# A change to a kernel

A Trainium2 kernel in raw Bass. Each change is traced through the code before it is run; then its result is given, and at the end why.

## The inputs

From the reference program:

~~~python
D_MODEL = 1024
BATCH = 1
SEQ = 512
DEPTH = 2
DEC_BATCH = 8
DEC_SEQ = 8
PAST_LEN = 2048
PAGE_SIZE = 128
N_META = 16
MLA_HEADS = 8
MLA_Q_RANK = 256
MLA_KV_RANK = 128
MLA_NOPE = 64
MLA_ROPE = 32
MLA_V = 64
MLA_SCALE = (MLA_NOPE + MLA_ROPE) ** -0.5
ROPE_THETA = 10000.0
Q_BLOCK = 128
GLA_HEADS = 4
GLA_DK = 32
GLA_DV = 64
GLA_GATE_RANK = 16
GLA_TAU = 16.0
ML_HEADS = 4
ML_DH = 64
ML_WIDTH = ML_HEADS * ML_DH
CONV_W = 4
CHUNK = 64
MIX_WIDTH = MLA_HEADS * MLA_V + GLA_HEADS * GLA_DV + ML_WIDTH
N_EXPERTS = 16
N_GROUPS = 4
E_PER_GROUP = N_EXPERTS // N_GROUPS
TOP_K = 2
D_EXPERT = 256
ALPHA = (2 * DEPTH) ** 0.25
BETA = (8 * DEPTH) ** -0.25
LN_EPS = 1e-5
RMS_EPS = 1e-6
IN_SIZES = (MLA_Q_RANK, MLA_KV_RANK, MLA_ROPE,
            GLA_HEADS * GLA_DK, GLA_HEADS * GLA_DK, GLA_HEADS * GLA_DV, GLA_GATE_RANK, GLA_HEADS * GLA_DV,
            ML_WIDTH, ML_WIDTH, ML_HEADS, ML_HEADS, ML_WIDTH)
D_IN = sum(IN_SIZES)
~~~

The reference program's inputs, by name, type and shape:

~~~text
x_prompt: float32 [1, 512, 1024]
x_sample: float32 [8, 8, 1024]
cache_kv_latent: float32 [2, 160, 128, 128]
cache_k_rope: float32 [2, 160, 128, 32]
state_gla: float32 [2, 8, 4, 32, 64]
state_mlstm_C: float32 [2, 8, 4, 64, 64]
state_mlstm_n: float32 [2, 8, 4, 64]
state_mlstm_m: float32 [2, 8, 4]
state_mlstm_conv: float32 [2, 8, 3, 256]
page_table: int32 [8, 16]
meta_tokens: float32 [16, 1024]
ln_in_g: float32 [1024]
ln_in_b: float32 [1024]
w_in: float32 [2, 1024, 1976]
mla_q_norm: float32 [2, 256]
mla_w_uq: float32 [2, 256, 768]
mla_kv_norm: float32 [2, 128]
mla_w_ukv: float32 [2, 128, 1024]
gla_w_a: float32 [2, 16, 128]
gla_b_a: float32 [2, 128]
gla_norm: float32 [2, 64]
ml_conv_w: float32 [2, 4, 256]
ml_conv_b: float32 [2, 256]
ml_w_q: float32 [2, 4, 64, 64]
ml_w_k: float32 [2, 4, 64, 64]
ml_b_i: float32 [2, 4]
ml_b_f: float32 [2, 4]
ml_norm: float32 [2, 256]
ml_skip: float32 [2, 256]
w_out: float32 [2, 1024, 1024]
ln1_g: float32 [2, 1024]
ln1_b: float32 [2, 1024]
ln2_g: float32 [2, 1024]
ln2_b: float32 [2, 1024]
router_w: float32 [1024, 16]
router_bias: float32 [16]
moe_w_gate: float32 [2, 16, 1024, 256]
moe_w_up: float32 [2, 16, 1024, 256]
moe_w_down: float32 [2, 16, 256, 1024]
~~~

## The kernel

This version passes the check below. Parts that the changes do not touch are left out, as marked.

~~~python
from contextlib import ExitStack
import numpy as np
import concourse.bass as bass
from concourse import mybir
F32 = mybir.dt.float32
I32 = mybir.dt.int32
BF16 = mybir.dt.bfloat16
ALU = mybir.AluOpType
ACT = mybir.ActivationFunctionType
AX = mybir.AxisListType
P = 128
D = 1024
KD = D // P
DEPTH = 2
# ... lines 15 to 17 left out
T = TP + NSEQ * TS
HALF = T // 2
TT = -(-T // P)
LAST = T - (TT - 1) * P
# ... lines 22 to 37 left out
E = 16
F = 256
ALPHA = float((2 * DEPTH) ** 0.25)
# ... lines 41 to 48 left out
SH = [slice(0, HALF), slice(HALF, T)]
COL = dict(cq=0, ckv=256, kr=384, gq=416, gk=544, gv=672, ga=928, gr=944, mu=1200, mv=1456, mi=1712, mo=1720)
CHUNKS = [("mu", 0), ("mu", 1), ("gq", 0), ("gk", 0), ("gv", 0), ("gv", 1), ("mv", 0), ("mv", 1),
          ("gr", 0), ("gr", 1), ("mo", 0), ("mo", 1), ("cq", 0), ("cq", 1), ("ckv", 0)]
# ... lines 53 to 58 stand in the diff
VROW, _n = {}, 0
for _k, _w in VEC:
    VROW[_k] = _n
    _n += DEPTH * _w
# ... lines 63 to 66 left out
def shape_constants():
# ... lines 68 to 73 left out
        full = np.zeros((P, a.shape[1]), f)
# ... lines 75 to 79 left out
    put("ones", np.ones((P, P)))
# ... lines 81 to 119 left out
def build(nc, I, O, at, ncols):
    with ExitStack() as ctx:
        def sb(name, shape, dt=F32):
            return ctx.enter_context(nc.sbuf_tensor(name, shape, dt))[tuple(slice(None) for _ in shape)]
        sems = {}
        def S(name):
            if name not in sems:
                sems[name] = ctx.enter_context(nc.semaphore(name))
            return sems[name]
        const = sb("const", [P, ncols])
        def cst(name, rows=P):
            a, w = at[name]
            return const[0:rows, a:a + w]
        ident, ones, block = cst("ident"), cst("ones"), cst("block")
# ... lines 134 to 142 left out
        routerw = sb("routerw", [P, KD, E])
        rbias = sb("rbias", [P, E])
        xT = sb("xT", [P, KD, T])
        zT = sb("zT", [P, KD, T])
        mix = sb("mix", [P, KD, T])
        wslot = sb("wslot", [P, NSLOT, KD, P])
        lnr = sb("lnr", [P, T])
        OVN = 28900
        over = sb("over", [P, OVN])
        ps = ctx.enter_context(nc.psum_tensor("ps", [P, 8, 512], F32))
        def col(name, l, k=0):
            r = VROW[name] + (l * VW[name] if name in VW else 0) + k
            return vec[:, r:r + 1]
# ... lines 156 to 158 left out
            def get(self, *dims):
                w = int(np.prod(dims))
                v = over[:, self.n:self.n + w]
                self.n += w
                assert self.n <= OVN, self.n
                if len(dims) == 2:
                    v = v.rearrange("p (a b) -> p a b", b=dims[1])
                elif len(dims) == 3:
                    v = v.rearrange("p (a b c) -> p a b c", b=dims[1], c=dims[2])
                elif len(dims) == 4:
                    v = v.rearrange("p (a b c d) -> p a b c d", b=dims[1], c=dims[2], d=dims[3])
                return v
        zflat = zT.rearrange("p a b -> p (a b)")
        mflat = mix.rearrange("p a b -> p (a b)")
        def tok(t, rows=P, cols=slice(0, D)):
            v = zflat[0:rows, t * D:(t + 1) * D] if t < 4 else mflat[0:rows, 0:D]
            return v[:, cols]
        def rows_of(t):
            return P if t < TT - 1 else LAST
# ... lines 178 to 242 left out
        qra = over[:, pq0:pq0 + 2 * T].rearrange("p (a b) -> p a b", b=T)
# ... lines 244 to 250 left out
        qrb = over[:, att.n - 2 * T:att.n].rearrange("p (a b) -> p a b", b=T)
        kgs = [kg0, zT.rearrange("p a b -> p (a b)")[:, 0:2 * KEYS_ROW * LAT].rearrange("p (s k) -> p s k", s=2)]
# ... lines 253 to 261 left out
        kro = lnr
        kT = kTr.get(2, PAST)
        assert kTr.n <= pq0
        krT = vt.rearrange("p a b -> p (a b)")[:, 0:2 * 512].rearrange("p (s k) -> p s k", s=2)
# ... lines 266 to 273 stand in the diff
        yt = moe.get(2, D)
        lnrow = moe.get(2, D)
        lists = Area(0)
        lists.n = moe.n - 2 * D - 2 * D
# ... lines 278 to 282 left out
        assert lists.n <= moe.n - 2 * D
        hot = xgT.rearrange("p a k n -> p (a k n)")[:, 0:2 * TT * P].rearrange("p (x t n) -> p x t n", x=2, t=TT)
        yg = over[:, 0:2 * TT * D].rearrange("p (a b) -> p a b", b=D)
        assert 2 * TT * D <= 2 * KD * 2 * F + 2 * 2 * D
        sc, sel, r3, r4 = (moe.get(TT, E) for _ in range(4))
        r12 = moe.get(2, TT, E)
        gs, gf, gn = (moe.get(TT, 4) for _ in range(3))
        gmax = moe.get(TT)
        gate = moe.get(2, TT)
        slotf = moe.get(2, TT)
# ... lines 293 to 298 stand in the diff
        bnst = sb("bnst", [P, TT, 2, 6])
        bnag = sb("bnag", [P, TT, 2])
        rstd = sb("rstd", [P, TT])
        shift = sb("shift", [P, TT])
        x_rows = nc.dram_tensor("x_rows", [T, D], F32, kind="Internal").ap()
        y_rows = nc.dram_tensor("y_rows", [NTILE * P, D], F32, kind="Internal").ap()
        def projection(j):
            name, part = CHUNKS[j]
            return dict(cq=cq, gv=gv, gr=gr, mv=mv, mo=mo)[name][:, part, :] if name not in ("ckv", "gq", "gk") \
                else dict(ckv=ckv, gq=gq, gk=gk)[name]
        def late_halves(c):
            n = 2 * (len(CHUNKS) - EARLY)
# ... lines 311 to 317 left out
        rel_sem = {"A": S("released_by_scalar"), "D": S("released_by_vector")}
        filled = S("bank_filled")
        def full(eng, key):
            eng.wait_ge(filled, index[key] + 1)
        def bank(key):
            return ps[:, index[key] % 8, :]
        def rel(ins, key, who):
            assert plan[index[key]] == who, key
            ins.then_inc(rel_sem[who], 1)
# ... lines 327 to 329 left out
            eng.drain().then_inc(S("stage_ended"), 1)
            eng.wait_ge(S("stage_ended"), 5 * barriers[name])
        def fetches(l, e):
# ... lines 333 to 339 stand in the diff
            mm = nc.tensor.matmul
            waited = {}
            def wait(name, v):
                pe.wait_ge(S(name), v)
# ... lines 344 to 349 left out
            def group(key, consumer):
                g = len(plan)
                plan.append(consumer)
                index[key] = g
                if g >= 8:
                    released(g - 8)
                return ps[:, g % 8, :]
            def drained(key):
                released(index[key])
            def done(ins):
# ... lines 360 to 377 stand in the diff
            done(tr(b[:, 0:P], vecrows[:, :], P))
            def to_features(n):
                wait("rows_normed", n + 1)
                wait("odd_rows_normed", n + 1)
                for k in range(KD):
                    for x in range(2):
                        b = group(("xin", n, k, x), "DA"[k % 2])
                        for t in ((0, 1, 2, 3), (4,))[x]:
                            q = rows_of(t)
                            i = tr(b[:, (t % 4) * P:(t % 4) * P + q], tok(t, q, slice(k * P, (k + 1) * P)), q)
                        done(i)
            to_features(0)
            for l in range(DEPTH):
                barrier(pe, "pe")
                def project(j, h):
                    u = wseq(l, "in", j)
                    wait(f"wslot{u % NSLOT}", 16 * (u // NSLOT + 1))
                    b = group(("in", l, j, h), "DA"[h] if CHUNKS[j][0] != "mu" else "A")
                    for k in range(KD):
                        i = mm(b[:, 0:HALF], wslot[:, u % NSLOT, k, :], xT[:, k, SH[h]], start=(k == 0), stop=(k == KD - 1))
                    done(i)
                    wlast[u] = ("in", l, j, 1)
                wait("state_rows_loaded", 32 * (l + 1))
                b = group(("stin", l), "D")
                for c in range(2):
                    i = tr(b[:, c * 32:(c + 1) * 32], srow[0:32, c * P:(c + 1) * P], 32)
# ... lines 404 to 415 left out
                drained(("small", l, 1))
# ... lines 417 to 441 left out
                drained(("in", l, EARLY - 1, 0))
                drained(("in", l, EARLY - 1, 1))
# ... lines 444 to 446 left out
                for c in range(NCH + 1):
# ... lines 448 to 475 left out
                    drained(("gtok", l, c))
                    drained(("ga_s", l, c))
# ... lines 478 to 506 left out
                    drained(("vtok", l, c))
                    drained(("qk", l, c))
# ... lines 509 to 524 left out
                    drained(("ktok", l, c))
# ... lines 526 to 611 left out
                drained(("wukT", l, 1))
                drained(("q", l, 3, 0))
                drained(("q", l, 3, 1))
# ... lines 615 to 620 left out
                drained(("kn", l, 3, 0))
                drained(("kn", l, 3, 1))
# ... lines 623 to 676 left out
                def mixed(u):
                    j, i_ = UNITS[u]
                    sl = u % 2
                    drained(("pp", l, u))
# ... lines 681 to 688 left out
                    drained(("pt", l, u, 0))
                    drained(("pt", l, u, 1))
# ... lines 691 to 697 left out
                drained(("vt", l, 4))
# ... lines 699 to 707 left out
                def scores_of(p_):
                    for s in range(2):
                        drained(("kT", l, p_, s, 3))
                        drained(("kT", l, p_, s, 2))
                        drained(("krT", l, p_, s))
# ... lines 713 to 738 left out
                def latents_of(p_):
                    drained(("psT", l, p_, 4))
                    drained(("psT", l, p_, 3))
# ... lines 742 to 752 left out
                def latents_turned(p_):
                    wait("so_scaled", l * (NSEQ // 2) + p_ + 1)
                    b = group(("oT", l, p_), "A")
                    done(tr(b[:, 0:P], osb, P))
                drained(("qlat", l))
# ... lines 758 to 768 left out
                drained(("oT", l, NSEQ // 2 - 1))
                b = group(("omla", l), "D")
                oh = oS.rearrange("p (s h t) -> p s h t", s=NSEQ, h=H)
                for hd in range(H):
                    i = mm(b[64 * (hd % 2):64 * (hd % 2) + 64, (hd // 2) * NS:(hd // 2 + 1) * NS], wukv[:, 512 + hd * MV:512 + (hd + 1) * MV], oh[:, :, hd, :],
                           start=True, stop=True)
# ... lines 775 to 805 stand in the diff
                mm(b[:, 4 * E:TT * E], cst("before")[0:LAST, :], r4[0:LAST, 4, :], start=False, stop=False)
                mm(b[:, TT * E:(TT + 1) * E], ones, r4[:, 0, :], start=False, stop=False)
                mm(b[:, E:TT * E], ones, r4[:, 0:1, :].to_broadcast([P, 4, E]), start=False, stop=False)
                for t in range(1, 4):
                    mm(b[:, (t + 1) * E:(TT + 1) * E], ones, r4[:, t:t + 1, :].to_broadcast([P, TT - t, E]), start=False, stop=False)
                done(mm(b[:, TT * E:(TT + 1) * E], ones[0:LAST, :], r4[0:LAST, 4, :], start=False, stop=True))
                wait("rows_hot", l + 1)
                b = group(("tokens", l), "D")
                for t in range(TT):
                    r = rows_of(t)
# ... lines 816 to 818 left out
                def turn(e):
                    wait(f"x_fetched{e % 3}", 16 * fetches(l, e))
                    for x in range(2):
                        b = group(("xg", l, e, x), "A")
                        for k in range(4):
                            i = tr(b[:, k * P:(k + 1) * P], xg[:, e % 3, (4 * x + k) * P:(4 * x + k + 1) * P], P)
                        done(i)
                def up(e):
                    wait(f"wgu{e % 2}", 32 * ((l * E + e) // 2 + 1))
                    for x in range(2):
                        drained(("xg", l, e, x))
# ... lines 830 to 839 left out
                def down(e):
                    wait(f"wdn{e % 2}", 16 * ((l * E + e) // 2 + 1))
                    drained(("hT", l, e))
# ... lines 843 to 858 left out
                def overflow(k, count):
                    with pe.If(count > k):
# ... lines 861 to 870 left out
                        for f in range(2):
                            i = tr(ps[:, 3, f * P:(f + 1) * P], hh[:, 0, f * P:(f + 1) * P], P)
# ... lines 873 to 882 left out
                if l + 1 < DEPTH:
# ... lines 884 to 888 left out
        def _(act):
            f_ = nc.scalar.activation
            def sig(ins, name, k=1):
                ins.then_inc(S(name), k)
            def log_of(key, out, scale, eps):
                full(act, key)
                rel(f_(out, bank(key)[:, 0:HALF], ACT.Ln, bias=eps, scale=scale), key, "A")
            def copy(key, dst, src, scale=None):
                full(act, key)
                if scale is None:
# ... lines 899 to 916 stand in the diff
                act.wait_ge(S("rows_var"), n + 1)
                f_(rstd, bnag[:, :, 1], ACT.Ln, bias=cst("epsln"))
                act.drain()
                sig(f_(rstd, rstd, ACT.Exp, scale=-0.5), "rows_root")
# ... lines 921 to 923 left out
                for t in range(1, TT, 2):
                    q = rows_of(t)
                    f_(tok(t, q), tok(t, q), ACT.Identity, bias=shift[0:q, t:t + 1], scale=rstd[0:q, t:t + 1])
                act.drain().then_inc(S("odd_rows_normed"), 1)
            def to_features(n, g, b, l):
                for k in range(1, KD, 2):
                    for x in range(2):
                        key = ("xin", n, k, x)
                        full(act, key)
                        q = slice(0, 512) if x == 0 else slice(512, T)
                        rel(f_(xT[:, k, q], bank(key)[:, 0:q.stop - q.start], ACT.Identity, bias=col(b, l, k), scale=col(g, l, k)), key, "A")
            root_of_rows(0)
            to_features(0, "ln_in_g", "ln_in_b", 0)
            for l in range(DEPTH):
                barrier(act, "act")
                for part in range(2):
                    copy(("in", l, part, 0), mup[:, part, CONV - 1:CONV - 1 + HALF], bank(("in", l, part, 0))[:, 0:HALF])
                    b = bank(("in", l, part, 1))
                    full(act, ("in", l, part, 1))
# ... lines 943 to 994 left out
                for c in range(NCH + 1):
# ... lines 996 to 1014 left out
                    if c == 3:
                        f_(mix[:, 4:6, :], gr, ACT.Exp, scale=-1.0).then_inc(S("gr_exp"), 1)
                    if c == 5:
                        f_(mo, mo, ACT.Exp, scale=-1.0).then_inc(S("mo_exp"), 1)
                act.drain().then_inc(S("chunks_out"), 1)
                act.wait_ge(filled, index[("nd", l, NCH)] + 1)
                f_(qm[:, 0:2, :], og, ACT.Square).then_inc(S("gla_sq"), 1)
# ... lines 1022 to 1112 left out
                def exps_of(p_):
                    act.wait_ge(S("ps_max"), l * (NSEQ // 2) + p_ + 1)
                    for q in range(5):
# ... lines 1116 to 1118 left out
                        i = f_(psm[:, q * 512:q * 512 + w], bank(key)[:, 0:w], ACT.Exp, bias=nmx[:, 0:1],
                               accum_out=sums[:, q:q + 1])
                        rel(i, key, "A")
# ... lines 1122 to 1124 left out
                for p_ in range(NSEQ // 2):
                    if p_ + 1 < NSEQ // 2:
                        keys_turned(p_ + 1)
                    for q in (1, 3):
                        copy(("psT", l, p_, q), psT[:, q * 512:(q + 1) * 512], bank(("psT", l, p_, q)))
                    if p_ + 1 < NSEQ // 2:
# ... lines 1131 to 1150 stand in the diff
                def gate_exp(e):
                    full(act, ("up", l, e))
                    if l * E + e >= 2:
                        act.wait_ge(S("h_done"), l * E + e - 1)
                    sig(f_(eh[:, e % 2, :], bank(("up", l, e))[:, 0:F], ACT.Exp, scale=-1.0), "hg_exp")
# ... lines 1156 to 1175 left out
                def overflow(k, count):
                    with act.If(count > k):
# ... lines 1178 to 1181 left out
                        f_(eh[:, 0, :], ps[:, 2, 0:F], ACT.Exp, scale=-1.0).then_inc(S(f"over_exp_{l}"), 1)
# ... lines 1183 to 1191 left out
                root_of_rows(l + 1, l + 1 < DEPTH)
                if l + 1 < DEPTH:
# ... lines 1194 to 1196 left out
        def _(dve):
            v = nc.vector
            tt, ts_, stt = v.tensor_tensor, v.tensor_scalar, v.scalar_tensor_tensor
            def sig(name):
                dve.drain().then_inc(S(name), 1)
# ... lines 1202 to 1219 stand in the diff
                v.reciprocal(x, x)
                dve.drain()
            def row_sums(t):
                q = rows_of(t)
                for x in range(2):
                    v.bn_stats(bnst[0:q, t, x, :], tok(t, q, slice(512 * x, 512 * x + 512)))
            def variances():
                dve.drain()
                for t in range(TT):
                    q = rows_of(t)
                    v.bn_aggr(bnag[0:q, t, :], bnst[0:q, t, :, :])
                sig("rows_var")
            def norm_rows(n):
                variances()
                dve.wait_ge(S("rows_root"), n + 1)
                stt(shift, bnag[:, :, 0], -1.0, rstd, ALU.mult, ALU.mult)
                sig("rows_shift")
                for t in range(0, TT, 2):
                    q = rows_of(t)
                    ts_(tok(t, q), tok(t, q), bnag[0:q, t, 0:1], rstd[0:q, t:t + 1], ALU.subtract, ALU.mult)
# ... lines 1240 to 1258 left out
            for l in range(DEPTH):
# ... lines 1260 to 1568 left out
                for p_ in range(NSEQ // 2):
# ... lines 1570 to 1574 left out
                    v.reciprocal(rs[:, 0:1], sums[:, 5:6])
# ... lines 1576 to 1579 left out
                    full(dve, key)
                    rel(ts_(osb, bank(key)[:, 0:LAT], rs[:, 0:1], None, ALU.mult), key, "D")
                    sig("so_scaled")
                    if p_ + 1 < NSEQ // 2:
# ... lines 1584 to 1597 stand in the diff
                dve.drain()
                se = sel.rearrange("p t (g e) -> p t g e", e=4)
                tt(pairs[:, :, :, 0:2], se[:, :, :, 0:4:2], se[:, :, :, 1:4:2], ALU.add)
                tt(pairs[:, :, :, 2:4], se[:, :, :, 0:2], se[:, :, :, 2:4], ALU.add)
# ... lines 1602 to 1606 left out
                other = sg4.unsqueeze(2).to_broadcast([P, 4 * TT, 4, 4])
                own = sg4.unsqueeze(3).to_broadcast([P, 4 * TT, 4, 4])
# ... lines 1609 to 1613 left out
                tt(gf, gs, gmax.unsqueeze(2).to_broadcast([P, TT, 4]), ALU.is_equal)
                tt(ties.rearrange("p g a b -> p g (a b)"), ties.rearrange("p g a b -> p g (a b)"),
                   cst("earlier4").unsqueeze(1).to_broadcast([P, 4 * TT, 16]), ALU.mult)
                dve.drain()
                v.tensor_tensor_scan(gn.rearrange("p t g -> p (t g)"), cst("reset4"), gf.rearrange("p t g -> p (t g)"), 0.0, ALU.mult, ALU.add)
                tt(beats, beats, ties, ALU.max)
                dve.drain()
                stt(gf, gn, 1.0, gf, ALU.is_equal, ALU.mult)
# ... lines 1622 to 1662 left out
                tt(in_tile, reach[:, :, :, 0:NTILE], reach[:, :, :, 1:NTILE + 1], ALU.subtract)
                dve.drain()
                stt(row12, row12, -float(P), slotf, ALU.mult, ALU.add)
                dve.drain()
                for t in range(TT):
                    for x in range(2):
                        ts_(hot[:, x, t, :], cst("iota"), row12[:, x, t:t + 1], cst("token")[:, t:t + 1], ALU.is_equal, ALU.mult)
# ... lines 1670 to 1673 left out
                rel(v.tensor_copy(fetch, bank(key)[:, 0:NTILE]), key, "D")
                sig("tokens_listed")
                for x in range(2):
                    tt(prod[:, x], r12[:, x], sc, ALU.mult)
                tt(tcmp, ovi.unsqueeze(1).to_broadcast([P, NOVER, E]), cst("iota")[:, 0:NOVER].unsqueeze(2).to_broadcast([P, NOVER, E]), ALU.is_le)
# ... lines 1679 to 1682 left out
                tt(gmax, gate[:, 0, :], gate[:, 1, :], ALU.add)
                ts_(dyn[:, 0:NOVER], tef[:, 0:NOVER], float(E - 1), None, ALU.min)
                v.tensor_copy(dyn[:, NOVER:NOVER + 1], ovi[:, E - 1:E])
                sig("overflow_known")
# ... lines 1687 to 1693 stand in the diff
                def gated(e_h, hg, hu, out):
                    ts_(e_h, e_h, 1.0, None, ALU.add)
                    dve.drain()
                    v.reciprocal(e_h, e_h)
# ... lines 1698 to 1701 left out
                def hidden(e):
# ... lines 1703 to 1705 left out
                    rel(gated(eh[:, e % 2, :], b[:, 0:F], b[:, F:2 * F], hh[:, e % 2, :]), key, "D")
# ... lines 1707 to 1749 left out
        def _(pool):
# ... lines 1751 to 1754 left out
            for l in range(DEPTH):
# ... lines 1756 to 1794 left out
                g.tensor_copy(kh[64:96, :, :], kro[64:96, 0:TP].unsqueeze(1).to_broadcast([ROPE, H, TP]))
                pool.drain().then_inc(S("keys_spread"), 1)
                for p_ in range(NSEQ // 2):
# ... lines 1798 to 1805 left out
                    for s in range(2):
                        sq_ = 2 * p_ + s
                        off = bass.IndirectOffsetOnAxis(ap=idx[:, sq_:sq_ + 1], axis=0)
                        g.indirect_dma_start(kgs[p_ % 2][:, s, :], None,
                                             I["cache_kv_latent"].rearrange("l n (a b) r -> (l n a) (b r)", b=KEYS_ROW), off)\
                            .then_inc(S(f"pages{s}_{p_ % 2}"), 16)
                        g.indirect_dma_start(krgs[p_ % 2][:, s, :], None,
                                             I["cache_k_rope"].rearrange("l n (a b) r -> (l n a) (b r)", b=KEYS_ROW), off)\
                            .then_inc(S(f"pages{s}_{p_ % 2}"), 16)
                barrier(pool, "pool")
# ... lines 1816 to 1822 stand in the diff
                    g.indirect_dma_start(xg[:, e % 3, :], None, x_rows, rows_at(fetch[:, e:e + 1])).then_inc(S(f"x_fetched{e % 3}"), 16)
                def fetch_overflow(k):
                    g.indirect_dma_start(xg[:, 1, :], None, x_rows, rows_at(fetch[:, E + k:E + k + 1])).then_inc(S(f"over_fetched_{l}"), 16)
# ... lines 1826 to 1840 left out
                for t in range(TT):
                    q = rows_of(t)
# ... lines 1843 to 1845 left out
            barrier(pool, "pool")
        @block_.sync
        def _(sp):
# ... lines 1849 to 1855 stand in the diff
                if j < len(CHUNKS):
                    c0 = COL[CHUNKS[j][0]] + P * CHUNKS[j][1]
                    src = I["w_in"][l][:, c0:c0 + P]
                else:
                    m = j - len(CHUNKS)
                    src = I["w_out"][l][:, m * P:(m + 1) * P]
                ld(wslot[:, u % NSLOT, :, :], src.rearrange("(k p) c -> p k c", p=P), f"wslot{u % NSLOT}")
            x = I["x_prompt"][0]
            full4 = zflat[:, 0:4 * D].rearrange("p (t d) -> p t d", d=D)
            ld(tok(0)[0:N_META], I["meta_tokens"], "x_loaded")
            ld(tok(0)[N_META:P], x[0:P - N_META, :], "x_loaded")
            ld(full4[:, 1:4, :], x[P - N_META:4 * P - N_META, :].rearrange("(t p) d -> p t d", p=P), "x_loaded")
            ld(tok(4)[0:N_META], x[4 * P - N_META:SEQ, :], "x_loaded")
            ld(tok(4)[N_META:N_META + NS], I["x_sample"].rearrange("s t d -> (s t) d"), "x_loaded")
            ld(const[:, :], I["consts"], "const_loaded")
            sp.wait_ge(S("vec_zeroed"), 1)
            src = dict(q_norm="mla_q_norm", kv_norm="mla_kv_norm", b_a="gla_b_a", conv_w="ml_conv_w", conv_b="ml_conv_b",
                       ml_norm="ml_norm", ml_skip="ml_skip", ln1_g="ln1_g", ln1_b="ln1_b", ln2_g="ln2_g", ln2_b="ln2_b")
            for name, w in VEC:
                r = VROW[name]
                if name == "gla_norm":
                    for a in range(2):
                        ld(vecrows[r:r + DEPTH, 64 * a:64 * a + 64], I["gla_norm"], "vec_loaded")
                elif name == "conv_w":
                    ld(vecrows[r:r + DEPTH * w, :], I["ml_conv_w"].rearrange("l i (k p) -> (l i k) p", p=P), "vec_loaded")
                else:
                    ld(vecrows[r:r + DEPTH * w, :], I[src[name]].rearrange("l (k p) -> (l k) p", p=P), "vec_loaded")
            for name in ("ln_in_g", "ln_in_b"):
                r = VROW[name]
                ld(vecrows[r:r + KD, :], I[name].rearrange("(k p) -> k p", p=P), "vec_loaded")
            ld(bif[:, 0:DEPTH], I["ml_b_i"].rearrange("l h -> h l"), "vec_loaded")
            ld(bif[:, DEPTH:2 * DEPTH], I["ml_b_f"].rearrange("l h -> h l"), "vec_loaded")
            def load_state_rows(l):
                ld(srow[0:24, :], I["state_mlstm_conv"][l].rearrange("s k w -> (s k) w"), "state_rows_loaded")
                ld(srow[24:32, :], I["state_mlstm_n"][l].rearrange("s h d -> s (h d)"), "state_rows_loaded")
            load_state_rows(0)
            for u in range(NSLOT):
                load_slot(u)
            for r in range(ROWS_PAGE):
                ld(ptab[r:P:ROWS_PAGE, :], I["page_table"].rearrange("s g -> g s"), "pages_table_loaded")
# ... lines 1896 to 1902 stand in the diff
                w = I["w_in"][l].rearrange("(k p) c -> p k c", p=P)
                kr = COL["kr"]
                for d0, s0, n in ((0, kr, ROPE), (32, kr + 16, 16), (48, kr, 16), (64, COL["ga"], GR), (96, COL["mi"], 2 * MH)):
                    ld(wsm[:, :, d0:d0 + n], w[:, :, s0:s0 + n], "wsmall_loaded")
                ld(wa[64:64 + GR, :], I["gla_w_a"][l], "rec_loaded")
                ld(sgs, I["state_gla"][l].rearrange("s h k v -> (h k) s v"), "rec_loaded")
                for j in range(2):
                    ld(cns[:, j, :, 0:DH], I["state_mlstm_C"][l][:, 2 * j:2 * j + 2].rearrange("s h d v -> (h d) s v"), "rec_loaded")
                ld(msS[0:4, :], I["state_mlstm_m"][l].rearrange("s h -> h s"), "rec_loaded")
                sp.wait_ge(S("rec_zeroed"), l + 1)
                for qk, nm in enumerate(("ml_w_q", "ml_w_k")):
                    for hd in range(MH):
                        a = slice(64 * (hd % 2), 64 * (hd % 2) + 64)
                        ld(wqk[a, qk, hd // 2, a], I[nm][l, hd], "wqk_loaded")
                sp.wait_ge(S("small_ready"), l + 1)
                ld(ig, small[96:100, :], "rows_moved")
                ld(fg, small[100:104, :], "rows_moved")
                if l + 1 < DEPTH:
                    sp.wait_ge(filled, index[("stin", l)] + 1)
                    load_state_rows(l + 1)
                for j in range(NSLOT, len(CHUNKS) + NSLOT):
                    load_slot(l * per + j)
                sp.wait_ge(S("gla_state"), (NCH + 1) * (l + 1))
                sp.wait_ge(S("ml_state"), (NCH + 1) * (l + 1))
                uq = I["mla_w_uq"][l].rearrange("(k p) (h c) -> k p h c", p=P, h=H)
# ... lines 1928 to 1931 left out
                ukv = I["mla_w_ukv"][l].rearrange("r (h c) -> r h c", h=H)
                for x in range(2):
                    ld(wukv[:, 512 * x:512 * (x + 1)].rearrange("p (h c) -> p h c", h=H), ukv[:, :, 64 * x:64 * (x + 1)], "att_loaded")
                barrier(sp, "sp")
                sp.wait_ge(S("ctok_ready"), l + 1)
# ... lines 1937 to 1940 left out
                sp.wait_ge(S("cache_rows_out"), 96 * (l + 1))
                barrier(sp, "sp")
                def load_expert(e):
                    if e >= 2:
                        sp.wait_ge(filled, index[("up", l, e - 2)] + 1)
                    for x, nm in enumerate(("moe_w_gate", "moe_w_up")):
                        ld(wgu[:, e % 2, :, x * F:(x + 1) * F], I[nm][l, e].rearrange("(k p) f -> p k f", p=P), f"wgu{e % 2}")
# ... lines 1948 to 1966 stand in the diff
                        ld(wgu[:, 0, :, x * F:(x + 1) * F], I[nm][l][bass.ds(e, 1)].rearrange("a (k p) f -> p (a k) f", p=P), f"over_weights_{l}")
                    ld(wdn[:, 0, :, :], I["moe_w_down"][l][bass.ds(e, 1)].rearrange("a (k p) d -> p (a k) d", p=P), f"over_weights_{l}")
                sp.wait_ge(S("overflow_known"), l + 1)
                count = sp.value_load(dyn[0:1, NOVER:NOVER + 1], min_val=0, max_val=NOVER)
                with sp.If(count > 0):
                    sp.wait_ge(filled, index[("dn", l, E - 2, 1)] + 1)
                    load_overflow(0)
                barrier(sp, "sp")
                def overflow(k, count):
                    with sp.If(count > k):
                        if k:
                            sp.wait_ge(S(f"over_down_{l}"), k)
                            load_overflow(k)
                        if k + 1 < NOVER:
# ... lines 1981 to 1989 stand in the diff
            for t in range(1, 4):
                sp.wait_ge(S("y_ready"), t + 1)
                ld(y[t * P - N_META:(t + 1) * P - N_META, :], tok(t), "y_out")
            sp.wait_ge(S("y_ready"), TT)
            ld(y[4 * P - N_META:SEQ, :], tok(4)[0:N_META], "y_out")
            ld(O["y_sample"].rearrange("s t d -> (s t) d"), tok(4)[N_META:N_META + NS], "y_out")
            sp.wait_ge(S("y_out"), 16 * (TT + 1))
            barrier(sp, "sp")
_INS = ["x_prompt", "x_sample", "cache_kv_latent", "cache_k_rope", "state_gla", "state_mlstm_C", "state_mlstm_n",
        "state_mlstm_m", "state_mlstm_conv", "page_table", "meta_tokens", "ln_in_g", "ln_in_b", "w_in", "mla_q_norm",
        "mla_w_uq", "mla_kv_norm", "mla_w_ukv", "gla_w_a", "gla_b_a", "gla_norm", "ml_conv_w", "ml_conv_b", "ml_w_q", "ml_w_k",
        "ml_b_i", "ml_b_f", "ml_norm", "ml_skip", "w_out", "ln1_g", "ln1_b", "ln2_g", "ln2_b", "router_w", "router_bias",
        "moe_w_gate", "moe_w_up", "moe_w_down"]
def _states(b, rows):
    return [(DEPTH, b, rows, LAT), (DEPTH, b, rows, ROPE), (DEPTH, b, GH, GK, GV), (DEPTH, b, MH, DH, DH), (DEPTH, b, MH, DH),
            (DEPTH, b, MH), (DEPTH, b, CONV - 1, MH * DH)]
# ... lines 2006 to 2008 left out
def kernel(**inputs):
# ... lines 2010 to 2016 left out
    ins["consts"] = nc.dram_tensor("in_consts", table.shape, _mybir.dt.float32, kind="ExternalInput").ap()
    for name in _INS:
        a = _np.ascontiguousarray(inputs[name])
        arrays["in_" + name] = a
        ins[name] = nc.dram_tensor("in_" + name, a.shape, _mybir.dt.from_np(a.dtype), kind="ExternalInput").ap()
# ... lines 2022 to 2026 left out
~~~

## The check

Each version is built for the chip and then run in the instruction-level simulator with its race detector on. The run must end, and the outputs must be finite and agree with the reference within bounds. A version can fail by a data race, a semaphore race, a deadlock, NaN or inf, wrong values, a read of memory that it has not written, or a refusal by the build. The simulator fills memory that was never written with NaN and refuses most reads of bytes that still belong to an earlier tile.

## Change 1, to the kernel above

~~~diff
--- before.py
+++ after.py
@@ -53,6 +53,8 @@
 EARLY = 8
 NTAIL = (CONV - 1) * (1 + NSEQ)
 NSLOT = 4
+PARTS = [slice(0, 3 * P), slice(3 * P, T)]
+TILES = [(0, 1, 2), (3, 4)]
 SMALL = 104
 VEC = [("q_norm", 2), ("kv_norm", 1), ("b_a", 1), ("gla_norm", 1), ("conv_w", 8), ("conv_b", 2), ("ml_norm", 2),
        ("ml_skip", 2), ("ln1_g", 8), ("ln1_b", 8), ("ln2_g", 8), ("ln2_b", 8)]
@@ -266,8 +268,11 @@
         moe = Area(0)
         wgu = moe.get(2, KD, 2 * F)
         wdn = moe.get(2, 2, D)
+        moe_xg = moe.n
         xg = moe.get(3, D)
         xgT = moe.get(2, KD, P)
+        moe_eh = moe.n
+        assert moe_eh - moe_xg >= TT * D
         eh = moe.get(2, F)
         hh = moe.get(2, F)
         hT = moe.get(2, 2, P)
@@ -293,6 +298,12 @@
         ov, ovi, ob = (moe.get(E) for _ in range(3))
         tcmp = moe.get(NOVER, E)
         tef = moe.get(NOVER + 1)
+        warm = sb("warm", [P, 1])
+        wrest = moe.get(KD - NSLOT, KD, P)
+        at_eh = moe_eh
+        zs = [over[:, at_eh:at_eh + KD * 3 * P].rearrange("p (k n) -> p k n", k=KD),
+              lnrow.rearrange("p a n -> p (a n)")[:, 0:KD * (T - 3 * P)].rearrange("p (k n) -> p k n", k=KD)]
+        rn = over[:, moe_xg:moe_xg + TT * D].rearrange("p (t d) -> p t d", d=D)
         slot = sb("slot", [P, 2, TT], I32)
         fetch = sb("fetch", [P, NTILE], I32)
         dyn = sb("dyn", [P, NOVER + 1], I32)
@@ -333,7 +344,7 @@
             return l * len(range(e % 3, E, 3)) + e // 3 + 1
         wlast = {}
         def wseq(l, what, j):
-            return l * (len(CHUNKS) + KD) + (j if what == "in" else len(CHUNKS) + j)
+            return l * (len(CHUNKS) + NSLOT) + (j if what == "in" else len(CHUNKS) + j)
         block_ = ctx.enter_context(nc.Block())
         @block_.tensor
         def _(pe):
@@ -360,18 +371,6 @@
                 ins.then_inc(filled, 1)
             def tr(out, in_, n):
                 return nc.tensor.transpose(out, in_, ident[0:n, 0:n])
-            def layer_norm(n):
-                for h in range(2):
-                    b = group(("mean", n, h), "D")
-                    for k in range(KD):
-                        i = mm(b[:, 0:HALF], ones, zT[:, k, SH[h]], start=(k == 0), stop=(k == KD - 1))
-                    done(i)
-                for h in range(2):
-                    wait("ln_squared", 2 * n + h + 1)
-                    b = group(("var", n, h), "A")
-                    for k in range(KD):
-                        i = mm(b[:, 0:HALF], ones, xT[:, k, SH[h]], start=(k == 0), stop=(k == KD - 1))
-                    done(i)
             wait("const_loaded", 16)
             wait("vec_loaded", 16 * (len(VEC) + 5))
             b = group("vec", "A")
@@ -775,31 +774,75 @@
                 done(i)
                 drained(("omla", l))
                 barrier(pe, "pe")
-                for m in range(KD):
-                    u = wseq(l, "out", m)
-                    wait(f"wslot{u % NSLOT}", 16 * (u // NSLOT + 1))
-                    for h in range(2):
-                        b = group(("out", l, m, h), "D")
+                def out_projection(part, m):
+                    w = PARTS[part].stop - PARTS[part].start
+                    if m < NSLOT:
+                        u = wseq(l, "out", m)
+                        wait(f"wslot{u % NSLOT}", 16 * (u // NSLOT + 1))
+                        weights = wslot[:, u % NSLOT]
+                        wlast[u] = ("out", l, 1, m)
+                    else:
+                        wait(f"w_out{m}", 16 * (l + 1))
+                        weights = wrest[:, m - NSLOT]
+                    b = group(("out", l, part, m), "D")
+                    for k in range(KD):
+                        i = mm(b[:, 0:w], weights[:, k, :], mix[:, k, PARTS[part]], start=(k == 0), stop=(k == KD - 1))
+                    done(i)
+                def sums_turned(t):
+                    part = 0 if t < 3 else 1
+                    o, q = (t - 3 * part) * P, rows_of(t)
+                    drained(("out", l, part, KD - 1))
+                    for x in range(2):
+                        b = group(("zr", l, t, x), "DA"[x])
+                        for k in range(4):
+                            i = tr(b[0:q, k * P:(k + 1) * P], zs[part][:, 4 * x + k, o:o + q], P)
+                        done(i)
+                def features_turned(part):
+                    wait("low_normed", TT * l + TILES[part][-1] + 1)
+                    wait("high_normed", TT * l + TILES[part][-1] + 1)
+                    for k in range(KD):
+                        b = group(("xf", l, part, k), "DA"[k % 2])
+                        for a, t in enumerate(TILES[part]):
+                            q = rows_of(t)
+                            i = tr(b[:, a * P:a * P + q], rn[0:q, t, k * P:(k + 1) * P], q)
+                        done(i)
+                def routed(part):
+                    drained(("xf", l, part, KD - 2))
+                    drained(("xf", l, part, KD - 1))
+                    b = group(("route", l, part), "A")
+                    for a, t in enumerate(TILES[part]):
+                        r = rows_of(t)
                         for k in range(KD):
-                            i = mm(b[:, 0:HALF], wslot[:, u % NSLOT, k, :], mix[:, k, SH[h]], start=(k == 0), stop=(k == KD - 1))
-                        done(i)
-                    wlast[u] = ("out", l, m, 1)
-                drained(("out", l, KD - 1, 1))
-                layer_norm(l)
-                wait("ln_done", l + 1)
-                b = group(("route", l), "A")
-                for t in range(TT):
-                    r = P if t < TT - 1 else LAST
-                    for k in range(KD):
-                        i = mm(b[0:r, t * E:(t + 1) * E], xT[:, k, t * P:t * P + r], routerw[:, k, :], start=(k == 0), stop=(k == KD - 1))
-                done(i)
-                for t in range(TT):
+                            i = mm(b[0:r, a * E:(a + 1) * E], xT[:, k, t * P:t * P + r], routerw[:, k, :], start=(k == 0), stop=(k == KD - 1))
+                    done(i)
+                def rows_turned(t):
                     q = rows_of(t)
+                    drained(("xf", l, t // 3, KD - 2))
+                    drained(("xf", l, t // 3, KD - 1))
                     for x in range(2):
                         b = group(("xt", l, t, x), "A")
                         for k in range(4):
                             i = tr(b[0:q, k * P:(k + 1) * P], xT[:, 4 * x + k, t * P:t * P + q], P)
                         done(i)
+                for m in range(KD):
+                    out_projection(0, m)
+                for t in range(3):
+                    out_projection(1, t)
+                    sums_turned(t)
+                for m in range(3, 6):
+                    out_projection(1, m)
+                features_turned(0)
+                out_projection(1, 6)
+                for t in range(3):
+                    rows_turned(t)
+                out_projection(1, 7)
+                sums_turned(3)
+                sums_turned(4)
+                routed(0)
+                features_turned(1)
+                routed(1)
+                rows_turned(3)
+                rows_turned(4)
                 wait("onehots", l + 1)
                 b = group(("rank", l), "D")
                 mm(b[:, 0:4 * E], cst("before"), r4[:, 0:4, :], start=True, stop=False)
@@ -899,18 +942,6 @@
                     rel(f_(dst, src, ACT.Copy), key, "A")
                 else:
                     rel(f_(dst, src, ACT.Copy, scale=scale), key, "A")
-            def layer_norm(n):
-                for h in range(2):
-                    act.wait_ge(S("ln_centred"), 2 * n + h + 1)
-                    sig(f_(xT[:, :, SH[h]], zT[:, :, SH[h]], ACT.Square), "ln_squared")
-                for h in range(2):
-                    log_of(("var", n, h), lnr[:, SH[h]], 1.0 / D, cst("epsln"))
-                act.drain()
-                sig(f_(lnr, lnr, ACT.Exp, scale=-0.5), "ln_root")
-                for k in range(KD):
-                    act.wait_ge(S("ln_scaled"), KD * n + k + 1)
-                    f_(xT[:, k, :], xT[:, k, :], ACT.Identity, bias=col("ln1_b", n, k))
-                act.drain().then_inc(S("ln_done"), 1)
             copy("vec", vec[:, :], bank("vec")[:, 0:P])
             act.drain().then_inc(S("vec_ready"), 1)
             def root_of_rows(n, rows=True):
@@ -1131,20 +1162,53 @@
                         exps_of(p_ + 1)
                     copy(("oT", l, p_), oS[:, p_ * P:(p_ + 1) * P], bank(("oT", l, p_))[:, 0:P])
                 barrier(act, "act")
-                layer_norm(l)
-                act.wait_ge(S("logits_zeroed"), l + 1)
-                key = ("route", l)
-                full(act, key)
-                b = bank(key).rearrange("p (t e) -> p t e", e=E)
-                f_(sc[:, 0:4, :], b[:, 0:4, :], ACT.Exp, scale=-1.0)
-                rel(f_(sc[0:LAST, 4, :], b[0:LAST, 4, :], ACT.Exp, scale=-1.0), key, "A")
-                act.drain().then_inc(S("logits_exp"), 1)
-                for t in range(TT):
+                f_(warm, cst("one"), ACT.Sqrt)
+                def root(t):
+                    q = rows_of(t)
+                    act.wait_ge(S("row_variance"), TT * l + t + 1)
+                    f_(rstd[0:q, t:t + 1], bnag[0:q, t, 1:2], ACT.Sqrt, bias=cst("epsln", q))
+                    act.drain().then_inc(S("row_deviation"), 1)
+                def high_normed(t):
+                    q = rows_of(t)
+                    act.wait_ge(S("row_shift"), TT * l + t + 1)
+                    key = ("zr", l, t, 1)
+                    full(act, key)
+                    rel(f_(rn[0:q, t, 512:D], bank(key)[0:q, :], ACT.Identity, bias=shift[0:q, t:t + 1], scale=rstd[0:q, t:t + 1]), key, "A")
+                    act.drain().then_inc(S("high_normed"), 1)
+                def features(part):
+                    n = PARTS[part].stop - PARTS[part].start
+                    for k in range(1, KD, 2):
+                        key = ("xf", l, part, k)
+                        full(act, key)
+                        rel(f_(xT[:, k, PARTS[part]], bank(key)[:, 0:n], ACT.Identity, bias=col("ln1_b", l, k), scale=col("ln1_g", l, k)), key, "A")
+                def rows_turned(t):
                     q = rows_of(t)
                     for x in range(2):
                         copy(("xt", l, t, x), tok(t, q, slice(512 * x, 512 * x + 512)), bank(("xt", l, t, x))[0:q, :])
-                    if t >= 3:
-                        act.drain().then_inc(S("x_rows_turned"), 1)
+                for t in range(3):
+                    root(t)
+                    high_normed(t)
+                features(0)
+                for t in range(3):
+                    rows_turned(t)
+                act.drain().then_inc(S("x_rows_turned"), 1)
+                root(3)
+                root(4)
+                high_normed(3)
+                high_normed(4)
+                act.wait_ge(S("logits_zeroed"), l + 1)
+                key = ("route", l, 0)
+                full(act, key)
+                rel(f_(sc[:, 0:3, :], bank(key)[:, 0:3 * E].rearrange("p (t e) -> p t e", e=E), ACT.Exp, scale=-1.0), key, "A")
+                features(1)
+                key = ("route", l, 1)
+                full(act, key)
+                f_(sc[:, 3, :], bank(key)[:, 0:E], ACT.Exp, scale=-1.0)
+                rel(f_(sc[0:LAST, 4, :], bank(key)[0:LAST, E:2 * E], ACT.Exp, scale=-1.0), key, "A")
+                act.drain().then_inc(S("logits_exp"), 1)
+                for t in (3, 4):
+                    rows_turned(t)
+                    act.drain().then_inc(S("x_rows_turned"), 1)
                 def x_in(e):
                     for x in range(2):
                         copy(("xg", l, e, x), xgT[:, e % 2, 4 * x:4 * x + 4, :], bank(("xg", l, e, x)).rearrange("p (k n) -> p k n", k=4))
@@ -1202,18 +1266,6 @@
             def copy(key, dst, src):
                 full(dve, key)
                 rel(v.tensor_copy(dst, src), key, "D")
-            def layer_norm(n, g, l):
-                for h in range(2):
-                    key = ("mean", n, h)
-                    full(dve, key)
-                    z = zT[:, :, SH[h]]
-                    i = stt(z, bank(key)[:, 0:HALF].unsqueeze(1).to_broadcast([P, KD, HALF]), -1.0 / D, z, ALU.mult, ALU.add)
-                    rel(i, key, "D")
-                    sig("ln_centred")
-                dve.wait_ge(S("ln_root"), n + 1)
-                for k in range(KD):
-                    stt(xT[:, k, :], zT[:, k, :], col(g, l, k), lnr, ALU.mult, ALU.mult)
-                    sig("ln_scaled")
             def one_over_one_plus(x):
                 ts_(x, x, 1.0, None, ALU.add)
                 dve.drain()
@@ -1584,14 +1636,53 @@
                         maxima_of(p_ + 1)
                 copy(("omla", l), mix[:, 0:4, TP:T], bank(("omla", l))[:, 0:4 * NS].rearrange("p (j t) -> p j t", j=4))
                 barrier(dve, "dve")
-                for m in range(KD):
-                    for h in range(2):
-                        key = ("out", l, m, h)
-                        full(dve, key)
-                        rel(stt(zT[:, m, SH[h]], xT[:, m, SH[h]], ALPHA, bank(key)[:, 0:HALF], ALU.mult, ALU.add), key, "D")
-                layer_norm(l, "ln1_g", l)
                 v.memset(sc, 1.0)
                 sig("logits_zeroed")
+                def summed(part, m):
+                    key = ("out", l, part, m)
+                    full(dve, key)
+                    n = PARTS[part].stop - PARTS[part].start
+                    rel(stt(zs[part][:, m, :], xT[:, m, PARTS[part]], ALPHA, bank(key)[:, 0:n], ALU.mult, ALU.add), key, "D")
+                def moments(t):
+                    q = rows_of(t)
+                    for x in range(2):
+                        full(dve, ("zr", l, t, x))
+                        v.bn_stats(bnst[0:q, t, x, :], bank(("zr", l, t, x))[0:q, :])
+                    dve.drain()
+                    v.bn_aggr(bnag[0:q, t, :], bnst[0:q, t, :, :])
+                    sig("row_variance")
+                def low_normed(t):
+                    q = rows_of(t)
+                    dve.wait_ge(S("row_deviation"), TT * l + t + 1)
+                    v.reciprocal(rstd[0:q, t:t + 1], rstd[0:q, t:t + 1])
+                    dve.drain()
+                    stt(shift[0:q, t:t + 1], bnag[0:q, t, 0:1], -1.0, rstd[0:q, t:t + 1], ALU.mult, ALU.mult)
+                    sig("row_shift")
+                    key = ("zr", l, t, 0)
+                    rel(ts_(rn[0:q, t, 0:512], bank(key)[0:q, :], bnag[0:q, t, 0:1], rstd[0:q, t:t + 1], ALU.subtract, ALU.mult), key, "D")
+                    sig("low_normed")
+                def features(part):
+                    n = PARTS[part].stop - PARTS[part].start
+                    for k in range(0, KD, 2):
+                        key = ("xf", l, part, k)
+                        full(dve, key)
+                        rel(ts_(xT[:, k, PARTS[part]], bank(key)[:, 0:n], col("ln1_g", l, k), col("ln1_b", l, k), ALU.mult, ALU.add), key, "D")
+                for m in range(KD):
+                    summed(0, m)
+                for t in range(3):
+                    summed(1, t)
+                    moments(t)
+                    low_normed(t)
+                for m in range(3, 6):
+                    summed(1, m)
+                features(0)
+                summed(1, 6)
+                summed(1, 7)
+                moments(3)
+                moments(4)
+                low_normed(3)
+                low_normed(4)
+                features(1)
                 dve.wait_ge(S("logits_exp"), l + 1)
                 one_over_one_plus(sc)
                 tt(sel, sc, rbias[:, :].unsqueeze(1).to_broadcast([P, TT, E]), ALU.add)
@@ -1687,7 +1778,7 @@
                 v.reciprocal(gmax, gmax)
                 dve.drain()
                 tt(gate, gate, gmax.unsqueeze(1).to_broadcast([P, 2, TT]), ALU.mult)
-                dve.wait_ge(S("x_rows_written"), 32 * (l + 1))
+                dve.wait_ge(S("x_rows_written"), 48 * (l + 1))
                 for t in range(TT):
                     q = rows_of(t)
                     ts_(tok(t, q), tok(t, q), ALPHA, None, ALU.mult)
@@ -1816,7 +1907,7 @@
                 def rows_at(ids):
                     return bass.IndirectOffsetOnAxis(ap=ids, axis=0)
                 pool.wait_ge(S("tokens_listed"), l + 1)
-                pool.wait_ge(S("x_rows_written"), 32 * (l + 1))
+                pool.wait_ge(S("x_rows_written"), 48 * (l + 1))
                 for e in range(E):
                     if e >= 3:
                         pool.wait_ge(filled, index[("xg", l, e - 3, 1)] + 1)
@@ -1849,7 +1940,7 @@
             def ld(dst, src, name):
                 return sp.dma_start(dst, src, allow_slow_non_contiguous=True).then_inc(S(name), 16)
             def load_slot(u):
-                per = len(CHUNKS) + KD
+                per = len(CHUNKS) + NSLOT
                 l, j = u // per, u % per
                 if u >= NSLOT:
                     sp.wait_ge(filled, index[wlast[u - NSLOT]] + 1)
@@ -1896,7 +1987,7 @@
             ld(y_rows[E * P:NTILE * P, :].rearrange("(i p) d -> p i d", p=P), over[:, 0:D].unsqueeze(1).to_broadcast([P, NOVER, D]), "rows_cleared")
             ld(routerw[:, :, :], I["router_w"].rearrange("(k p) e -> p k e", p=P), "router_loaded")
             ld(rbias[:, :], I["router_bias"].rearrange("(a e) -> a e", a=1).to_broadcast([P, E]), "router_loaded")
-            per = len(CHUNKS) + KD
+            per = len(CHUNKS) + NSLOT
             sp.wait_ge(S("rows_cleared"), 16)
             for l in range(DEPTH):
                 barrier(sp, "sp")
@@ -1948,19 +2039,24 @@
                     if e >= 2:
                         sp.wait_ge(filled, index[("dn", l, e - 2, 1)] + 1)
                     ld(wdn[:, e % 2, :, :], I["moe_w_down"][l, e].rearrange("(k p) d -> p k d", p=P), f"wdn{e % 2}")
+                for m in range(NSLOT, KD):
+                    ld(wrest[:, m - NSLOT], I["w_out"][l][:, m * P:(m + 1) * P].rearrange("(k p) c -> p k c", p=P), f"w_out{m}")
                 load_expert(0)
                 load_expert(1)
-                for j in range(NSLOT, KD):
-                    load_slot(l * per + len(CHUNKS) + j)
+                sp.wait_ge(S("x_rows_turned"), 3 * l + 1)
+                ld(x_rows[0:3 * P, :].rearrange("(t p) d -> p t d", p=P), full4[:, 0:3, :], "x_rows_written")
+                sp.wait_ge(S("x_rows_turned"), 3 * l + 2)
+                ld(x_rows[3 * P:4 * P, :], tok(3), "x_rows_written")
+                sp.wait_ge(S("x_rows_turned"), 3 * l + 3)
+                ld(x_rows[4 * P:T, :], tok(4, LAST), "x_rows_written")
                 if l == DEPTH - 1:
                     for a, nm in enumerate(("ln2_g", "ln2_b")):
                         ld(lnrow[:, a, :], I[nm][l:l + 1, :].to_broadcast([P, D]), "ln_rows_loaded")
-                sp.wait_ge(S("x_rows_turned"), 2 * l + 1)
-                ld(x_rows[0:4 * P, :].rearrange("(t p) d -> p t d", p=P), full4, "x_rows_written")
-                sp.wait_ge(S("x_rows_turned"), 2 * l + 2)
-                ld(x_rows[4 * P:T, :], tok(4, LAST), "x_rows_written")
                 for e in range(2, E):
                     load_expert(e)
+                if l + 1 < DEPTH:
+                    for j in range(NSLOT):
+                        load_slot((l + 1) * per + j)
                 def load_overflow(k):
                     e = sp.value_load(dyn[0:1, k:k + 1], min_val=0, max_val=E - 1)
                     for x, nm in enumerate(("moe_w_gate", "moe_w_up")):
@@ -1981,9 +2077,6 @@
                             overflow(k + 1, count)
                 overflow(0, count)
                 barrier(sp, "sp")
-                if l + 1 < DEPTH:
-                    for j in range(NSLOT):
-                        load_slot((l + 1) * per + j)
             y = O["y_prompt"][0]
             sp.wait_ge(S("y_ready"), 1)
             ld(y[0:P - N_META, :], tok(0)[N_META:P], "y_out")
~~~

### Trace

1. Hunks in order.
- Constants: PARTS = [0:384, 384:T], TILES.
- Areas: `moe_xg`, `moe_eh` and an assert.
- New `warm`, `wrest`, `zs` (on eh onward and on lnrow), `rn` (on xg and xgT).
- `wseq`: period becomes 15+4=19.
- PE: `layer_norm` leaves; out projection splits by part; groups `zr`, `xf` and `route` per part come in, and `xt` moves into `rows_turned`.
- ACT: `layer_norm` leaves; `root`, `high_normed`, `features`, `rows_turned` come in; `x_rows_turned` becomes 3 per layer.
- DVE: `layer_norm` leaves; `summed`, `moments`, `low_normed`, `features` come in; `x_rows_written` waits become 48(l+1), on Pool too.
- SP: `per` becomes 19, `w_out4..7` loads, three x_rows stores, later lnrow load, earlier next-layer slot loads.

2. Shapes. NS is 64 and the prompt has 528 rows, so T=592, TT=5, LAST=80, and part 1 is 208 wide. Both 384 and 208 fit a 512-column bank. In `sums_turned`, t=4 gives o=128, q=80, ending at 208, the edge of `zs[1]`. In `features_turned(1)` the columns are 0:128 and 128:208.

3. Space in `over`, in floats. wgu 8192, wdn 4096, so moe_xg=12288. xg 3072 and xgT 2048 give moe_eh=17408; the difference 5120 = TT*D meets the assert. eh, hh, hT reach 18944, yt 20992, lnrow 23040. Then 320, 160, 60, 5, 10, 10 and 48 give 23653, plus 17*NOVER+1 and wrest 4096: 27750+17*NOVER. With OVN 28900, NOVER may be up to 67, and two choices for 592 tokens at 128 rows need about ten. `warm` adds one column.

4. Do the aliases collide? `zs[0]` is 17408..20480 (eh, hh, hT, part of yt and of the lists). `zs[1]` is 20992..22656, inside lnrow. `sc` begins at 23040, so the early memset is clear. Experts 0 and 1 load into 0..12288, below rn. `hot` lies on rn tiles 3 and 4, but DVE writes it after `logits_exp`, which follows `route,1`, issued after PE read rn in `features_turned(1)`. Pool writes xg only after `tokens_listed` and 48 of `x_rows_written`. Lists are written after `logits_exp`, too.

5. Can the lnrow load overwrite `zs[1]`? It now stands after `sp.wait_ge(S("x_rows_turned"), 3 * l + 3)`, which follows the fills of xt 4, and PE turned `zs[1]` before those. Matmuls complete in program order, so the load is behind the reads.

6. Weights. For l=0 the out slots are u=15..18 and SP loads j=4..18. `wlast[u] = ("out", l, 1, m)` names the second, last use. Next-layer loads u=19..22 wait on u-4=15..18. Slot 3 receives u=3,7,11,15,19; PE waits 64 for u=15 and 80 for u=19. Load 19 cannot start before out(1,0) is filled. `wrest` is loaded after the barrier beside `load_expert(0)`; PE waits 16(l+1) per m, each with its own semaphore.

7. Release order matters, since each consumer has one counter. PE's D groups: out(0,0..7); out(1,t), zr(t,0) for t=0..2; out(1,3..5); xf0 even; out(1,6); out(1,7); zr(3,0); zr(4,0); xf1 even. DVE releases: summed(0,·); per t summed(1,t) then low_normed(t); summed(1,3..5); features(0); summed 6, 7; low 3; low 4; features(1). Same order. PE's A groups: zr(0..2,1); xf0 odd; six xt; zr(3,1); zr(4,1); route 0; xf1 odd; route 1; four xt. ACT: high 0..2, features(0), rows 0..2, high 3, 4, route 0, features(1), route 1, rows 3, 4. Same order.

8. Can the eight-bank ring lock? Number from out(0,0)=0: zr(0,·)=9,10, out(1,1)=11, zr(2,·)=15,16, out(1,3..5)=17..19, xf0=20..27, out(1,6)=28, xt=29..34, out(1,7)=35, zr3=36,37, zr4=38,39, route0=40, xf1=41..48, route1=49. Group 17 needs 9, released by low_normed(0), which needs only root(0). Group 27 needs 19, which DVE sums before features(0). Group 28 needs 20, in features(0). Group 36 needs 28, summed after features(0). `moments(4)` precedes `low_normed(3)`; zr4 needs 30 and 31, xt copies that ACT makes before root(3). Group 48 needs 40: ACT releases route 0 before features(1). PE's `low_normed` wait of 5l+5 is met, as DVE needs only root(3), root(4) by then. `logits_zeroed` comes at the stage's start. No cycle.

9. PSUM shared by DVE and ACT: DVE reads both zr banks in `moments`, and ACT reads bank x=1 in `high_normed` only after `row_shift`, behind DVE's drains. Meanwhile DVE's `ts_` reads bank x=0, another bank. The x=1 bank is released by ACT, later than DVE's read. No collision.

10. The statistics chain: `bn_stats`, drain, `bn_aggr`, drain with `row_variance`; ACT Sqrt of var+eps, drain with `row_deviation`; reciprocal, drain, shift, drain with `row_shift`. Counts run 5l+t+1 in t order on both engines. Every same-engine read after write has its drain. The rows 0:q bound all operands, so rows above 80 in tile 4 are not read. ACT computes rstd*z + shift with shift = -mean*rstd, equal to DVE's form.

11. xT is residual input and output. ACT writes odd k of part 0 after xf0 is filled; PE had waited `low_normed` 5l+3, behind drained summed(0,·). summed(1,·) reads other columns, 384 on. features(1) follows 5l+5, behind summed(1,7). PE reads xT after draining xf KD-2 and KD-1, the last of each counter.

12. zT and mix: ACT writes tok(0..2) in zT, whose attention use as kgs[1] ended at the barrier. tok(4) lies in mix, written after xt 4, behind all out projections on PE. Stores: drains give 3l+1, +2, +3; three DMAs give 48 per layer. DVE scales tok only after 48. rstd and shift are rewritten in the row norm long after ACT's high_normed(4), which precedes `logits_exp`.

13. Operands: `stt` and `ts_` take one PSUM tensor each; writes go to SBUF. `cst("one")` must be a one-column constant; its `put` is in left-out lines. `warm` is written and never read. Removed waits (`ln_done`, `ln_root`, `ln_centred`, `ln_scaled`, `ln_squared`) leave together with their increments in the printed code.

14. Weighing: no fault was found in the printed lines. The riskiest new access is `zs`/`rn` laid over expert and lnrow space, closed by the `x_rows_turned` 3l+3 wait and the `logits_exp` chain; next is the release order, which matches. The residue is the unseen constant and unseen users of renamed keys. The forecast is that the version passes.

Verdict before the run: it passes the check (chance of passing: 88 in 100).

### Result

The version passed the check. It also gave the right result on a Trainium2 chip.

## Why change 1 passed

A near version failed with a semaphore race:

~~~text
SemaphoreRace: PE (I-2253) waits for semaphore $147 w_out_rest >= 16, which can be met by SP (I-12705) (incremented it to 16) and also by SP (I-12708) (incremented it to 64): on hardware the wait may pass after either.
~~~

From that version to this one:

~~~diff
--- before.py
+++ after.py
@@ -299,4 +299,5 @@
         tcmp = moe.get(NOVER, E)
         tef = moe.get(NOVER + 1)
+        warm = sb("warm", [P, 1])
         wrest = moe.get(KD - NSLOT, KD, P)
         at_eh = moe_eh
@@ -782,5 +783,5 @@
                         wlast[u] = ("out", l, 1, m)
                     else:
-                        wait("w_out_rest", 16 * ((KD - NSLOT) * l + m - NSLOT + 1))
+                        wait(f"w_out{m}", 16 * (l + 1))
                         weights = wrest[:, m - NSLOT]
                     b = group(("out", l, part, m), "D")
@@ -817,4 +818,6 @@
                 def rows_turned(t):
                     q = rows_of(t)
+                    drained(("xf", l, t // 3, KD - 2))
+                    drained(("xf", l, t // 3, KD - 1))
                     for x in range(2):
                         b = group(("xt", l, t, x), "A")
@@ -1160,5 +1163,5 @@
                     copy(("oT", l, p_), oS[:, p_ * P:(p_ + 1) * P], bank(("oT", l, p_))[:, 0:P])
                 barrier(act, "act")
-                f_(rstd[:, 0:1], cst("one"), ACT.Sqrt)
+                f_(warm, cst("one"), ACT.Sqrt)
                 def root(t):
                     q = rows_of(t)
@@ -2038,5 +2041,5 @@
                     ld(wdn[:, e % 2, :, :], I["moe_w_down"][l, e].rearrange("(k p) d -> p k d", p=P), f"wdn{e % 2}")
                 for m in range(NSLOT, KD):
-                    ld(wrest[:, m - NSLOT], I["w_out"][l][:, m * P:(m + 1) * P].rearrange("(k p) c -> p k c", p=P), "w_out_rest")
+                    ld(wrest[:, m - NSLOT], I["w_out"][l][:, m * P:(m + 1) * P].rearrange("(k p) c -> p k c", p=P), f"w_out{m}")
                 load_expert(0)
                 load_expert(1)
~~~

The place most easily broken is the completion signalling of the four `wrest` loads. SP issues them back to back, for m = 4 to 7, with no wait between them, while PE consumes them one at a time.

The near version let all four add to `w_out_rest`, and PE waited `16 * ((KD - NSLOT) * l + m - NSLOT + 1)`, so 16 for m = 4 in layer 0. The message says that wait can be met by I-12705, which brought the count to 16, and also by I-12708, which brought it to 64. Those are likely the first and the fourth of the four loads.

The rule is on the Trainium skill's DMA page. A DMA raises its semaphore through up to 16 engines that finish independently, and when DMAs in flight together share one semaphore, a wait that counts only some of them can pass before those have landed. PE could therefore have read weights that had not landed.

This version loads into `f"w_out{m}"` and waits with `wait(f"w_out{m}", 16 * (l + 1))`. In each layer one load raises each semaphore. The layer-1 loads are issued behind later `barrier(sp, "sp")` calls, which PE reaches only after its layer-0 waits. The count 16 then means that exact load.

The other differing lines, the drains in `rows_turned` and the `warm` operand, are not named by the message.

The trace in hindsight. The forecast was right. Step 6 decided it: "each with its own semaphore" is the property the near version lacked, though the step does not state the sharing rule and the final weighing ranks `zs`/`rn` first. Step 13 says "`stt` and `ts_` take one PSUM tensor each"; the `stt` that writes `shift` takes none, so the fact is at most one. The offsets of step 3 and the group numbers 0 to 49 of step 8 recount correctly. Step 3 guessed NOVER from about ten tiles, step 13 left the width of `cst("one")` open, and step 4 put the list writes after `logits_exp` partly on left-out lines. The pass settles that the build accepts the space and the operand, and that no unseen user of a renamed key breaks it.

To carry over. When several loads issued without waits between them feed a consumer that uses them one by one, check that each load has its own semaphore or that the wait counts them all, and that the next layer's increment is ordered after this layer's wait or after the increments which that wait counts.
